# A change to a kernel

A Trainium2 kernel in Tile. Each change is traced through the code before it is run; then its result is given, and at the end why.

## The inputs

From the reference program:

~~~python
D_MODEL = 2048
BATCH = 1
SEQ = 256
DEPTH = 1
MLSTM_HEADS = 8
MLSTM_QK_DIM = 128
MLSTM_V_DIM = 256
MLSTM_QK_WIDTH = MLSTM_HEADS * MLSTM_QK_DIM
MLSTM_V_WIDTH = MLSTM_HEADS * MLSTM_V_DIM
CHUNK = 64
CONV_WIDTH = D_MODEL
CONV_GROUPS = 16
CONV_K = 3
EPS = 1e-6
SPLIT_WIDTHS = (
    MLSTM_QK_WIDTH, MLSTM_QK_WIDTH,
    MLSTM_V_WIDTH, MLSTM_V_WIDTH, MLSTM_V_WIDTH,
    MLSTM_HEADS, MLSTM_HEADS,
    CONV_WIDTH, CONV_WIDTH, CONV_WIDTH, CONV_WIDTH,
    D_MODEL, D_MODEL,
)
IN_WIDTH = sum(SPLIT_WIDTHS)
kernel_name = "hybrid_mlstm_shortconv_gated_block"
_drawn_inputs = setup_inputs
def setup_inputs(seed: int = 0) -> dict:
    key = jax.random.key(seed)
    ks = jax.random.split(key, 16)
    d = D_MODEL
    nrm = jax.random.normal
    x = nrm(ks[0], (BATCH, SEQ, d), jnp.float32)
    c = nrm(ks[1], (BATCH, d), jnp.float32)
    norm1_w = 1.0 + 0.05 * nrm(ks[2], (DEPTH, d), jnp.float32)
    w_ada = 0.3 * d ** -0.5 * nrm(ks[3], (DEPTH, d, 3 * d), jnp.float32)
    b_ada = 0.02 * nrm(ks[4], (DEPTH, 3 * d), jnp.float32)
    w_in = d ** -0.5 * nrm(ks[5], (DEPTH, d, IN_WIDTH), jnp.float32)
    b_in = 0.02 * nrm(ks[6], (DEPTH, IN_WIDTH), jnp.float32)
    offs = _split_offsets()
    f_off = offs[6]
    b_in = b_in.at[:, f_off:f_off + MLSTM_HEADS].add(jnp.linspace(3.0, 6.0, MLSTM_HEADS, dtype=jnp.float32))
    conv_w = CONV_K ** -0.5 * nrm(ks[7], (DEPTH, CONV_K, CONV_WIDTH), jnp.float32)
    headnorm_w = 1.0 + 0.05 * nrm(ks[8], (DEPTH, MLSTM_V_WIDTH), jnp.float32)
    w_proj_a = MLSTM_V_WIDTH ** -0.5 * nrm(ks[9], (DEPTH, MLSTM_V_WIDTH, d), jnp.float32)
    w_proj_b = CONV_WIDTH ** -0.5 * nrm(ks[10], (DEPTH, CONV_WIDTH, d), jnp.float32)
    w_out = d ** -0.5 * nrm(ks[11], (DEPTH, d, d), jnp.float32)
    normf_w = 1.0 + 0.05 * nrm(ks[12], (d,), jnp.float32)
    return {"x": x, "c": c, "norm1_w": norm1_w, "w_ada": w_ada, "b_ada": b_ada,
            "w_in": w_in, "b_in": b_in, "conv_w": conv_w, "headnorm_w": headnorm_w,
            "w_proj_a": w_proj_a, "w_proj_b": w_proj_b, "w_out": w_out, "normf_w": normf_w}
def setup_inputs(seed=0):
    import zlib
    import numpy as np
    out = dict(_drawn_inputs(seed))
    spreads = {}
    factors = {'norm1_w': 5.51, 'b_ada': 4.959, 'headnorm_w': 200.0}
    for name, (base, spread) in spreads.items():
        noise = np.random.default_rng([zlib.crc32(name.encode()), seed]).standard_normal(out[name].shape)
        drawn = base * np.exp(spread * noise) if base else spread * noise
        out[name] = __import__('jax').numpy.asarray(drawn.astype(out[name].dtype))
    for name, factor in factors.items():
        out[name] = (out[name] * factor).astype(out[name].dtype)
    return out
~~~

## The kernel

This version passes the check below.

~~~python
from collections import deque
from contextlib import ExitStack
import concourse.bass as bass
import concourse.tile as tile
from concourse import mybir
from concourse._compat import with_exitstack
F32 = mybir.dt.float32
F32R = mybir.dt.float32r
AF = mybir.ActivationFunctionType
ALU = mybir.AluOpType
PSUM = bass.MemoryType.PSUM
S, D, NH, DK, DV = 256, 2048, 8, 128, 256
EPS = 1e-6
VW = DV + 2
OFF = {"qk": 0, "v": 2048, "o": 4096, "z": 6144, "if": 8192, "u": 8208, "B": 10256, "C": 12304,
       "zb": 14352, "gA": 16400, "gB": 18448}
COLS = ["n1", "b_shift", "b_scale", "b_gate", "qk", "gA", "gB", "u", "B", "C", "zb", "cw0", "cw1", "cw2"]
COL = {n: 16 * i for i, n in enumerate(COLS)}
NCOL = 16 * len(COLS) + 1
ROWS = ["c", "v", "o", "z", "hn", "nf"]
SEGMENTS = [("qk", 0, 2), ("v", 0, 2), ("o", 0, 5), ("z", 0, 8), ("gA", 0, 10),
            ("qk", 2, 16), ("z", 8, 16), ("o", 5, 16), ("v", 2, 16), ("gA", 10, 16)]
ADA = (-2.5, 0.8, 0.45)
FEATURE = ("qk", "gA")
KEEP = 4
WARM = (7, 0, 4, 3, 5)
TAIL = ((0, 512), (1024, 512), (512, 256), (1536, 256), (768, 256), (1792, 256))
def units():
    for grp, k0, k1 in SEGMENTS:
        for k in range(k0, k1):
            for half in range(2):
                yield ("outer", grp, k, half)
    for i in range(2):
        yield ("if", "if", i, 0)
    for j in range(4):
        for i in range(8):
            yield ("inner", "gB", j, i)
    for j in range(4):
        for grp in ("u", "C", "B", "zb"):
            for i in range(8):
                yield ("inner", grp, j, i)
    for j in range(4):
        for grp in ("yA", "yB"):
            for i in range(8):
                yield ("inner", grp, j, i)
    for k in range(16):
        for half in range(2):
            yield ("out", "out", k, half)
UNITS = list(units())
@with_exitstack
def body(ctx: ExitStack, tc: tile.TileContext, wu, wa, xT_d, x_d, cols_d, rows_d, out_d):
    nc = tc.nc
    act, dve, pool, pe, sync = nc.scalar, nc.vector, nc.gpsimd, nc.tensor, nc.sync
    slots = ctx.enter_context(tc.tile_pool(name="slots", bufs=1))
    wp = ctx.enter_context(tc.tile_pool(name="wp", bufs=1))
    ps = ctx.enter_context(tc.tile_pool(name="ps", bufs=2, space=PSUM))
    dram = ctx.enter_context(tc.tile_pool(name="dram", bufs=1, space=bass.MemoryType.DRAM))
    ctx.enter_context(tc.manual_schedule())
    RAW, AB, HL, HD = 6, 4, 3, 2
    def slot(tag, shape, name, dt=F32):
        return slots.tile(shape, dt, name=name, tag=tag)
    def psum(tag, name):
        return ps.tile([128, 2, 512], F32, name=name, tag=tag)
    def bcast_row(name, lo=0, n=D):
        return bass.AP(tensor=rows_d.tensor, offset=rows_d.offset + ROWS.index(name) * D + lo, ap=[[0, 128], [1, n]])
    cols = slot("cols", [128, NCOL], "cols")
    ident = slot("ident", [128, 128], "ident")
    ones = slot("ones", [128, 128], "ones")
    eps_c = slot("eps", [128, 1], "eps_c")
    dummy = slot("dummy", [128, 1], "dummy")
    def col(name, i, n=1):
        return cols[:, COL[name] + i:COL[name] + i + n]
    c_b = slot("cb", [128, D], "c_b")
    xT = slot("s2", [128, 16, S], "xT")
    c_row = slot("s3", [128, D], "c_row")
    dve.memset(c_row[:, 0:1024], 0.0)
    pool.memset(c_row[:, 1024:2048], 0.0)
    dve.memset(ones, 1.0)
    dve.memset(dummy, 1.0)
    dve.memset(eps_c, EPS)
    for i in range(4):
        sync.dma_start(xT[:, 4 * i:4 * i + 4, :], xT_d[:, 4 * i:4 * i + 4, :])
        if i == 0:
            sync.dma_start(c_row[0:1, :], rows_d[ROWS.index("c"):ROWS.index("c") + 1, :])
    sync.dma_start(cols, cols_d)
    pool.affine_select(ident, ones, pattern=[[-1, 128]], compare_op=ALU.is_equal, fill=0.0, base=0,
                       channel_multiplier=1)
    identr = slot("identr", [NH, NH], "identr", F32R)
    act.activation(identr, ident[0:NH, 0:NH], AF.Copy)
    NU = len(UNITS)
    pieces = [(part, k, half) for k in range(16) for part in (1, 0) for half in range(2)]
    pieces += [(2, k, half) for k in range(16) for half in range(2)]
    stream = []
    at = [0.0] * 4
    for n in range(4, len(pieces)):
        at.append(ADA[0] if n == 4 else at[-1] + 1.0 / ADA[1 if pieces[n][0] < 2 else 2])
    nxt = 0
    for u in range(NU):
        v = max(u - HD, 0)
        need = 4 * (UNITS[v][2] + 1) if UNITS[v][0] == "outer" else 64
        while nxt < len(pieces) and (at[nxt] <= u or nxt < need):
            stream.append(("a", nxt))
            nxt += 1
        stream.append(("w", u))
    raw, head, rest, ada = {}, {}, {}, {}
    state = {"issued": 0, "done": 0, "w": 0, "a": 0}
    def issue():
        while state["issued"] < len(stream):
            what, n = stream[state["issued"]]
            if what == "w":
                if n >= state["w"] + RAW:
                    return
                raw[n] = wp.tile([128, 1024], F32, name=f"raw{n}", tag="raw", bufs=RAW)
                sync.dma_start(raw[n], wu[n])
            else:
                if n >= state["a"] + AB:
                    return
                ada[n] = wp.tile([128, 1024], F32, name=f"ada{n}", tag="ada", bufs=AB)
                part, k, half = pieces[n]
                sync.dma_start(ada[n], wa[part, k, half])
            state["issued"] += 1
    issue()
    act.activation(dummy, dummy, AF.Silu)
    warm = psum("a", "warm")
    def keep_warm(n):
        for _ in range(n):
            pe.matmul(warm[:, 0, 0:128], lhsT=ones, rhs=ones, start=True, stop=True)
    keep_warm(WARM[0])
    cps = []
    for i in range(2):
        cp = psum("g", f"c{i}")
        cps.append(cp)
        for b in range(2):
            lo = 1024 * i + 512 * b
            pe.matmul(cp[:, b, :], lhsT=ones, rhs=c_row[:, lo:lo + 512], start=True, stop=True)
    keep_warm(WARM[1])
    ssq = psum("a", "ssq")
    sqs = []
    def silu_c(j):
        act.activation(c_b[:, 1024 * j:1024 * j + 1024], cps[j].rearrange("p a n -> p (a n)"), AF.Silu)
    for i in range(4):
        sq = slot(f"s{4 + i}", [128, 4, S], f"sq{i}")
        sqs.append(sq)
        act.activation(sq, xT[:, 4 * i:4 * i + 4, :], AF.Square)
        if i % 2 == 1:
            pool.tensor_tensor(sq, sq, sqs[i - 1], op=ALU.add)
            for b in range(4):
                for t in range(2):
                    pe.matmul(ssq[:, t, 0:128], lhsT=sq[:, b, 128 * t:128 * t + 128], rhs=ones,
                              start=(i == 1 and b == 0), stop=(i == 3 and b == 3))
            keep_warm(WARM[2] if i == 1 else 0)
    silu_c(0)
    silu_c(1)
    act.activation(dummy, ones[:, 0:1], AF.Sqrt)
    rs = slot("rs", [128, 2, 1], "rs")
    rstd_b = wp.tile([128, S], F32, name="rstd_b", tag="drest", bufs=2)
    rb = psum("g", "rb")
    act.activation(rs, ssq[:, :, 0:1], AF.Sqrt, bias=eps_c, scale=1.0 / D)
    keep_warm(WARM[3])
    act.activation(dummy, warm[:, 0, 0:1], AF.Copy)
    def x_norm():
        dve.reciprocal(rs, rs)
        for t in range(2):
            dg = wp.tile([128, 128], F32, name=f"dg{t}", tag="dmat", bufs=2)
            act.activation(dg, ident, AF.Copy, scale=rs[:, t, :])
            pe.matmul(rb[:, 0, 128 * t:128 * t + 128], lhsT=ones, rhs=dg, start=(t == 0), stop=(t == 1),
                      skip_group_check=True)
        keep_warm(WARM[4])
        act.activation(rstd_b, rb[:, 0, 0:S], AF.Copy)
    bs1 = slot("bs1", [128, 16], "bs1")
    dve.tensor_scalar(bs1, cols[:, COL["b_scale"]:COL["b_scale"] + 16], 1.0, None, op0=ALU.add)
    hH = slot("s0", [128, 16, S], "hH", F32R)
    hL = slot("s1", [128, 16, S], "hL", F32R)
    acc = slot("acc", [128, 3, 16, 2], "acc")
    ab = slot("ab", [128, 2, 16], "ab")
    gate = slot("gate", [128, 16], "gate")
    def ada_piece(n):
        part, k, half = pieces[n]
        t = ada.pop(n)
        dve.scalar_tensor_tensor(t, t, 1.0, c_b[:, half * 1024:half * 1024 + 1024], op0=ALU.mult, op1=ALU.mult,
                                 accum_out=acc[:, part, k, half:half + 1])
        if n == 2:
            x_norm()
        if part == 0 and half == 1:
            a, b = ab[:, 0, k:k + 1], ab[:, 1, k:k + 1]
            dve.scalar_tensor_tensor(a, acc[:, 1, k, 0:1], bs1[:, k:k + 1], acc[:, 1, k, 1:2], op0=ALU.add, op1=ALU.add)
            dve.tensor_tensor(a, a, col("n1", k), op=ALU.mult)
            dve.scalar_tensor_tensor(b, acc[:, 0, k, 0:1], col("b_shift", k), acc[:, 0, k, 1:2], op0=ALU.add, op1=ALU.add)
            if k == 0:
                dve.tensor_tensor(xT[:, 0, :], xT[:, 0, :], rb[:, 0, 0:S], op=ALU.mult)
            if k < 15:
                pool.tensor_tensor(xT[:, k + 1, :], xT[:, k + 1, :], rstd_b, op=ALU.mult)
            act.activation(hH[:, k, :], xT[:, k, :], AF.Identity, bias=b, scale=a)
            hk = wp.tile([128, S], F32, name=f"h{k}", tag="dmat", bufs=2)
            act.activation(hk, xT[:, k, :], AF.Identity, bias=b, scale=a)
            if k == 0:
                split_head(0)
            dve.tensor_tensor(hL[:, k, :], hk, hH[:, k, :].bitcast(F32), op=ALU.subtract)
        if n == len(pieces) - 1:
            dve.tensor_tensor(gate, acc[:, 2, :, 0], acc[:, 2, :, 1], op=ALU.add)
            dve.tensor_tensor(gate, gate, cols[:, COL["b_gate"]:COL["b_gate"] + 16], op=ALU.add)
    keepH, keepL = {}, {}
    def split_head(n):
        head[n] = wp.tile([128, 1024], F32R, name=f"wh{n}", tag="wh", bufs=HL)
        dve.tensor_copy(head[n], raw[n])
    def split(n):
        kind, grp, k, half = UNITS[n]
        if kind == "out" and k >= 16 - KEEP:
            i = (k - (16 - KEEP)) * 2 + half
            head[n], rest[n] = keepH[i], keepL[i]
        else:
            if n:
                head[n] = wp.tile([128, 1024], F32R, name=f"wh{n}", tag="wh", bufs=HL)
            if kind != "if":
                rest[n] = wp.tile([128, 1024], F32R, name=f"wl{n}", tag="wl", bufs=HL)
        r = raw.pop(n)
        if n:
            act.activation(head[n], r, AF.Copy)
        if kind == "if":
            hv = head[n].rearrange("p (k c) -> p k c", k=8)[:, :, 64:128]
            rv = r.rearrange("p (k c) -> p k c", k=8)[:, :, 64:128]
            dve.tensor_tensor(hv, rv, hv.bitcast(F32), op=ALU.subtract)
            return
        dve.tensor_tensor(rest[n], r, head[n].bitcast(F32), op=ALU.subtract)
    def advance(upto):
        while state["done"] < len(stream):
            what, n = stream[state["done"]]
            if what == "w":
                if n > upto:
                    return
                split(n)
                state["w"] = n + 1
            else:
                ada_piece(n)
                state["a"] = n + 1
            state["done"] += 1
            issue()
    def mm_feature(tiles, w, j, sH, sL, k, first, last):
        wH, wL = w
        nb = 4 * len(tiles)
        def block(x):
            return x[k // 4][:, k % 4, :] if isinstance(x, list) else x[:, k, :]
        passes = ((wH, sH, first, False), (wH, sL, False, False), (wL, sH, False, last))
        for w, h, st, en in passes:
            for b in range(nb):
                o = tiles[b // 4].rearrange("p a (b n) -> p (a b) n", b=2)[:, b % 4, :]
                pe.matmul(o, lhsT=w[:, j + 128 * b:j + 128 * b + 128], rhs=block(h), start=st and b % 2 == 0,
                          stop=en and b % 2 == 1, skip_group_check=True)
    def mm_token(o, w, c0, aH, aL, k, t, first, last, banks=(0, 1)):
        wH, wL = w
        ts = slice(128 * t, 128 * t + 128)
        for a, ww, st, en in ((aH, wH, first, False), (aH, wL, False, False), (aL, wH, False, last)):
            for b in banks:
                pe.matmul(o[:, b, :], lhsT=a[:, k, ts], rhs=ww[:, c0 + 512 * b:c0 + 512 * b + 512], start=st, stop=en,
                          skip_group_check=True)
    ml = {}
    fillers = deque()
    later = deque()
    def run_fillers(n):
        for _ in range(min(n, len(fillers) + len(later))):
            (fillers or later).popleft()()
    dest = {}
    visits = {}
    def outer_begin(grp):
        if grp not in dest:
            tag = {"qk": "s3", "v": "s4", "o": "s5", "z": "s6", "gA": "s7"}[grp]
            if grp == "v":
                dest[grp] = slot(tag, [128, 2, NH, VW], "v_ext")
                dve.memset(dest[grp][:, :, :, DV:DV + 1], 1.0)
                dve.memset(dest[grp][:, :, :, DV + 1:VW], 0.0)
            elif grp in FEATURE:
                dest[grp] = slot(tag, [128, 16, S], grp)
            else:
                dest[grp] = slot(tag, [128, 2, D], grp)
        visits[grp] = visits.get(grp, 0) + 1
    def outer_evac(grp, half, tiles):
        d = dest[grp]
        for i, p in enumerate(tiles):
            if grp in FEATURE:
                b0 = half * 8 + 4 * i
                pv = p.rearrange("p a (b n) -> p (a b) n", b=2)
                if visits[grp] == 1:
                    act.activation(d[:, b0:b0 + 4, :], pv, AF.Copy)
                else:
                    dve.tensor_tensor(d[:, b0:b0 + 4, :], pv, d[:, b0:b0 + 4, :], op=ALU.add)
            else:
                if grp == "v":
                    dd = d[:, i, 4 * half:4 * half + 4, :DV]
                    pv = p.rearrange("p a (b n) -> p (a b) n", b=2)
                else:
                    dd = d[:, i, half * 1024:half * 1024 + 1024]
                    pv = p.rearrange("p a n -> p (a n)")
                if visits[grp] == 1:
                    act.activation(dd, pv, AF.Copy)
                else:
                    dve.tensor_tensor(dd, pv, dd, op=ALU.add)
    row_tiles = {}
    def row_load(row):
        def go():
            for half in range(2):
                bc = wp.tile([128, 1024], F32, name=f"{row}_{half}", tag="bc", bufs=2)
                sync.dma_start(bc, bcast_row(row, half * 1024, 1024))
                row_tiles[row, half] = bc
        return go
    def row_op(grp, row, op):
        d = dest[grp]
        def part(half, i):
            def go():
                bc = row_tiles[row, half]
                if grp == "v":
                    dd, bb = d[:, i, 4 * half:4 * half + 4, :DV], bc.rearrange("p (h n) -> p h n", h=4)
                else:
                    dd, bb = d[:, i, half * 1024:half * 1024 + 1024], bc
                dve.tensor_tensor(dd, dd, bb, op=op)
            return go
        return [part(half, i) for half in range(2) for i in range(2)]
    def activate(d, func):
        def part(i):
            return lambda: act.activation(d[:, i], d[:, i], func)
        return [part(i) for i in range(d.shape[1])]
    def idle():
        pass
    def outer_after(grp, last_visit):
        if not last_visit:
            return
        d = dest[grp]
        if grp in FEATURE:
            def biased(b):
                def go():
                    for i in (b, b + 1):
                        act.activation(d[:, i, :], d[:, i, :], AF.Sigmoid if grp == "gA" else AF.Identity, bias=col(grp, i))
                return go
            if grp == "qk":
                fillers.append(row_load("z"))
            (later if grp == "gA" else fillers).extend([biased(b) for b in range(0, 16, 2)])
            return
        parts = row_op(grp, grp, ALU.add)
        if grp == "v":
            vL = {}
            vH = slot("s2", [128, 2, NH, VW], "vH", F32R)
            ml["v"] = vH, vL
            def v_split(t, half):
                hs = slice(4 * half, 4 * half + 4)
                def go():
                    act.activation(vH[:, t, hs, :], d[:, t, hs, :], AF.Copy)
                    vL[t, half] = wp.tile([128, 4, VW], F32R, name=f"vL{t}{half}", tag="ada", bufs=AB)
                    dve.tensor_tensor(vL[t, half], d[:, t, hs, :], vH[:, t, hs, :].bitcast(F32), op=ALU.subtract)
                return go
            splits = [v_split(t, half) for half in range(2) for t in range(2)]
            fillers.extend(parts[:2] + [idle] + parts[2:] + [idle] + splits)
        elif grp == "o":
            for f in parts:
                fillers.extend([f, idle])
            fillers.append(row_load("v"))
            fillers.extend(activate(d.rearrange("p t (a n) -> p (t a) n", a=2), AF.Sigmoid))
        elif grp == "z":
            for f in parts:
                fillers.extend([f, idle])
            fillers.append(row_load("hn"))
            fillers.extend(activate(d.rearrange("p t (a n) -> p (t a) n", a=2), AF.Silu))
            for f in row_op("z", "hn", ALU.mult):
                fillers.extend([f, idle])
            fillers.append(row_load("o"))
    def gates_rows(pif):
        R = slot("cb", [NH, 8, S], "gate_rows")
        ml["R"] = R
        def row(i):
            def go():
                lo = 32 * i
                act.activation(R[:, i, :], pif[lo:lo + NH, 0, :S], AF.Identity, bias=cols[lo:lo + NH, NCOL - 1:NCOL])
                act.activation(R[:, 2 + i, :], pif[64 + lo:64 + lo + NH, 0, :S], AF.Copy)
                dve.tensor_tensor(R[:, i, :], R[:, i, :], R[:, 2 + i, :], op=ALU.add)
            return go
        fillers.extendleft([row(0), row(1)])
    def gates_math():
        R = ml["R"]
        r = [R[:, i, :] for i in range(8)]
        def one():
            dve.tensor_scalar(r[2], r[1], -1.0, None, op0=ALU.mult)
            dve.tensor_tensor(r[3], r[1], r[2], op=ALU.max)
            act.activation(r[3], r[3], AF.Exp, scale=-1.0)
        def two():
            dve.tensor_scalar(r[4], r[3], 1.0, None, op0=ALU.add)
            act.activation(r[5], r[4], AF.Ln)
            dve.tensor_scalar(r[6], r[4], -1.0, None, op0=ALU.add)
            dve.tensor_tensor(r[6], r[3], r[6], op=ALU.subtract)
            dve.reciprocal(r[7], r[4])
        def three():
            dve.tensor_tensor(r[6], r[6], r[7], op=ALU.mult)
            dve.tensor_tensor(r[5], r[5], r[6], op=ALU.add)
            dve.scalar_tensor_tensor(r[1], r[1], 0.0, r[5], op0=ALU.min, op1=ALU.subtract)
            dve.memset(r[2], 0.0)
            dve.tensor_tensor_scan(r[3], r[1], r[2], 0.0, op0=ALU.add, op1=ALU.add)
        def four():
            dve.tensor_tensor(r[0], r[0], r[3], op=ALU.subtract)
            dve.tensor_tensor_scan(r[4], r[0], r[0], 0.0, op0=ALU.max, op1=ALU.max)
            dve.tensor_scalar(r[5], r[4], -1.0, None, op0=ALU.mult)
            mr = slot("mrow", [NH, 2, S], "mrow", F32R)
            ml["mr"] = mr[:, 0, :], mr[:, 1, :]
            act.activation(mr[:, 0, :], r[5], AF.Copy)
            dve.tensor_tensor(mr[:, 1, :], r[5], mr[:, 0, :].bitcast(F32), op=ALU.subtract)
            dve.scalar_tensor_tensor(r[6], r[3], -1.0, r[4], op0=ALU.mult, op1=ALU.subtract)
        return [one, two, three, four]
    def gates_cols():
        R = ml["R"]
        pt = psum("a", "gates_t")
        for t in range(2):
            ts = slice(128 * t, 128 * t + 128)
            pe.transpose(pt[:, 0, t * 8:t * 8 + 8], R[:, 0, ts], ident[0:NH, 0:NH])
            pe.transpose(pt[:, 0, 16 + t * 8:24 + t * 8], R[:, 6, ts], ident[0:NH, 0:NH])
        gc = slot("gcols", [128, 2, 2, NH], "gcols")
        ml["a"], ml["enm"] = gc[:, 0], gc[:, 1]
        act.activation(gc[:, 0].rearrange("p t h -> p (t h)"), pt[:, 0, 0:16], AF.Copy)
        act.activation(gc[:, 1].rearrange("p t h -> p (t h)"), pt[:, 0, 16:32], AF.Exp)
        ml["ss"] = slot("ss", [128, 2, NH], "ss")
    def stage_a(h):
        qk = dest["qk"]
        ml["started"] = h + 1
        p = psum("a", f"sc{h}")
        q, k = qk[:, h, :], qk[:, NH + h, :]
        pe.matmul(p[:, 0, 0:256], lhsT=k[:, 0:128], rhs=q, start=True, stop=False, skip_group_check=True)
        pe.matmul(p[:, 0, 256:384], lhsT=k[:, 128:256], rhs=q[:, 128:256], start=False, stop=True, skip_group_check=True)
        pick = identr[:, h:h + 1].to_broadcast([NH, 128])
        pe.matmul(p[:, 1, 0:256], lhsT=pick, rhs=ml["mr"][0], start=True, stop=False)
        pe.matmul(p[:, 1, 0:256], lhsT=pick, rhs=ml["mr"][1], start=False, stop=True)
        ml["p", h] = p
    def stage_b1(h):
        p = ml["p", h]
        d = wp.tile([128, 3, 128], F32, name=f"d{h}", tag="dmat", bufs=2)
        df = d.rearrange("p a n -> p (a n)")
        for lo, hi, t in ((0, 256, 0), (256, 384, 1)):
            dve.tensor_scalar(df[:, lo:hi], p[:, 1, 128 * t:256], ml["a"][:, t, h:h + 1], 0.0, op0=ALU.add, op1=ALU.min)
        act.activation(df, df, AF.Exp)
        pool.affine_select(d[:, 0:3:2, :], d[:, 0:3:2, :], pattern=[[0, 2], [1, 128]], compare_op=ALU.is_ge,
                           fill=0.0, base=0, channel_multiplier=-1)
        ml["d", h] = d
    def stage_b2(h):
        p = ml.pop(("p", h))
        df = ml["d", h].rearrange("p a n -> p (a n)")
        dve.scalar_tensor_tensor(df, p[:, 0, 0:384], DK ** -0.5, df, op0=ALU.mult, op1=ALU.mult)
        dH = wp.tile([128, 3, 128], F32R, name=f"dh{h}", tag="dhead", bufs=2)
        dL = wp.tile([128, 3, 128], F32R, name=f"dl{h}", tag="drest", bufs=2)
        act.activation(dH, ml["d", h], AF.Copy)
        ml["d", h] = dH, dL, ml["d", h]
    def stage_b3(h):
        dH, dL, d = ml["d", h]
        dve.tensor_tensor(dL, d, dH.bitcast(F32), op=ALU.subtract)
        ml["d", h] = dH, dL
    def stage_c(h):
        dH, dL = ml.pop(("d", h))
        vH, vL = ml["v"]
        p = psum("a", f"num{h}")
        for t in range(2):
            terms = []
            for s in range(t + 1):
                vh, vl = vH[:, s, h, :], vL[s, h // 4][:, h % 4, :]
                terms += [(dH[:, t + s, :], vh), (dH[:, t + s, :], vl), (dL[:, t + s, :], vh)]
            for i, (d, v) in enumerate(terms):
                pe.matmul(p[:, t, :VW], lhsT=d, rhs=v, start=(i == 0), stop=(i == len(terms) - 1))
        ml["n", h] = p
    def stage_d(h):
        p = ml.pop(("n", h))
        o = dest["o"]
        dn = wp.tile([128, 2, 1], F32, name=f"dn{h}", tag="dn", bufs=2)
        den = p[:, :, DV:DV + 1]
        dve.scalar_tensor_tensor(dn, den, -1.0, ml["enm"][:, :, h:h + 1], op0=ALU.mult, op1=ALU.max)
        dve.tensor_tensor(dn, den, dn, op=ALU.max)
        dve.reciprocal(dn, dn)
        for t in range(2):
            ov = o[:, t, h * DV:h * DV + DV]
            dve.scalar_tensor_tensor(ov, p[:, t, :DV], dn[:, t, :], ov, op0=ALU.mult, op1=ALU.mult)
    def stage_s(h):
        o = dest["o"]
        junk = wp.tile([128, 2, DV], F32, name=f"sq_{h}", tag="bc", bufs=2)
        for t in range(2):
            act.activation(junk[:, t, :], o[:, t, h * DV:h * DV + DV], AF.Square, accum_out=ml["ss"][:, t, h:h + 1])
    def stage_e():
        ss = ml["ss"]
        act.activation(ss, ss, AF.Sqrt, bias=eps_c, scale=1.0 / DV)
        dve.reciprocal(ss, ss)
    def stage_y(h):
        o, z, ss = dest["o"], dest["z"], ml["ss"]
        for t in range(2):
            c = slice(h * DV, h * DV + DV)
            dve.scalar_tensor_tensor(o[:, t, c], o[:, t, c], ss[:, t, h:h + 1], z[:, t, c], op0=ALU.mult, op1=ALU.mult)
    def stage_t(i):
        o = dest["o"]
        if i == 0:
            ml["haH"] = slot("s3", [128, 16, S], "haH", F32R)
            ml["haL"] = []
        p = psum("a", f"yt{i}")
        pv = p.rearrange("p a (b n) -> p (a b) n", b=2)
        for b in range(4):
            for t in range(2):
                kb = 4 * i + b
                pe.transpose(pv[:, b, 128 * t:128 * t + 128], o[:, t, 128 * kb:128 * kb + 128], ident)
        hh, ll = ml["haH"][:, 4 * i:4 * i + 4, :], wp.tile([128, 4, S], F32R, name=f"haL{i}", tag="ada", bufs=AB)
        ml["haL"].append(ll)
        act.activation(hh, pv, AF.Copy)
        dve.tensor_tensor(ll, pv, hh.bitcast(F32), op=ALU.subtract)
        if i == 3:
            ml["x"] = slot("s5", [128, 2, D], "x_res")
            sync.dma_start(ml["x"], x_d.rearrange("(t p) d -> p t d", p=128))
    def queue_mlstm():
        def heads(*calls):
            live = [(f, h) for f, h in calls if 0 <= h < NH]
            def go():
                for f, h in live:
                    f(h)
            return go
        fillers.extend(gates_math())
        fillers.extend([idle, idle, gates_cols])
        for i in range(NH + 3):
            fillers.append(heads((stage_s, i - 4), (stage_b1, i - 1)))
            fillers.append(heads((stage_b2, i - 1), (stage_d, i - 3), (stage_b3, i - 1)))
            fillers.append(heads((stage_c, i - 2), (stage_a, i)))
        fillers.append(lambda: (stage_s(NH - 1), stage_e()))
        def y2(i):
            return lambda: (stage_y(i), stage_y(i + 1))
        def yt(i):
            return lambda: stage_t(i)
        fillers.extend([y2(0), y2(2), yt(0), y2(4), yt(1), y2(6), yt(2), idle, yt(3)])
    hb = {}
    def operands(grp):
        if grp == "yA":
            return ml["haH"], ml["haL"]
        if grp == "yB":
            return hb["H"], hb["L"]
        return hH, hL
    def inner_evac(grp, j, p):
        pv = p.rearrange("p a (b n) -> p (a b) n", b=2)
        blocks = [4 * j + b for b in range(4)]
        js = slice(4 * j, 4 * j + 4)
        if grp == "gB":
            if j == 0:
                hb["g"] = slot("s4", [128, 16, S], "gB")
            g = hb["g"][:, js, :]
            for b in range(4):
                act.activation(g[:, b, :], pv[:, b, :], AF.Identity, bias=col("gB", blocks[b]))
        elif grp == "u":
            if j == 0:
                hb["cv"] = slot("cb", [128, 2, 4, S], "conv_tmp")
            u = hb["cv"][:, 0]
            for b in range(4):
                act.activation(u[:, b, :], pv[:, b, :], AF.Identity, bias=col("u", blocks[b]))
        elif grp == "C":
            cu = wp.tile([128, 4, S + 2], F32, name=f"cu{j}", tag="bc", bufs=2)
            u, y = hb["cv"][:, 0], hb["cv"][:, 1]
            pool.memset(cu[:, :, 0:2], 0.0)
            for b in range(4):
                dve.scalar_tensor_tensor(cu[:, b, 2:], pv[:, b, :], col("C", blocks[b]), u[:, b, :],
                                         op0=ALU.add, op1=ALU.mult)
            def conv(b):
                def go():
                    dve.tensor_scalar(y[:, b, :], cu[:, b, 0:S], col("cw0", blocks[b]), None, op0=ALU.mult)
                    dve.scalar_tensor_tensor(y[:, b, :], cu[:, b, 1:S + 1], col("cw1", blocks[b]), y[:, b, :],
                                             op0=ALU.mult, op1=ALU.add)
                    dve.scalar_tensor_tensor(y[:, b, :], cu[:, b, 2:S + 2], col("cw2", blocks[b]), y[:, b, :],
                                             op0=ALU.mult, op1=ALU.add)
                return go
            fillers.extend([conv(b) for b in range(4)])
        elif grp == "B":
            y = hb["cv"][:, 1]
            for b in range(4):
                dve.scalar_tensor_tensor(y[:, b, :], pv[:, b, :], col("B", blocks[b]), y[:, b, :],
                                         op0=ALU.add, op1=ALU.mult)
        elif grp == "zb":
            sz, y = hb["cv"][:, 0], hb["cv"][:, 1]
            for b in range(4):
                act.activation(sz[:, b, :], pv[:, b, :], AF.Silu, bias=col("zb", blocks[b]))
            if j == 0:
                hb["H"] = slot("s2", [128, 16, S], "hbH", F32R)
                hb["L"] = slot("s6", [128, 16, S], "hbL", F32R)
            def one():
                dve.tensor_tensor(y, y, sz, op=ALU.mult)
            def two():
                act.activation(hb["H"][:, js, :], y, AF.Copy)
                dve.tensor_tensor(hb["L"][:, js, :], y, hb["H"][:, js, :].bitcast(F32), op=ALU.subtract)
            fillers.extend([one, two])
        elif grp == "yA":
            g = dest["gA"][:, js, :]
            dve.tensor_tensor(g, pv, g, op=ALU.mult)
        elif grp == "yB":
            g = hb["g"][:, js, :]
            dve.tensor_tensor(g, pv, g, op=ALU.mult)
            if j == 0:
                hb["mH"] = slot("s0", [128, 16, S], "mH", F32R)
                hb["mL"] = slot("s1", [128, 16, S], "mL", F32R)
            a = dest["gA"][:, js, :]
            def merge():
                dve.tensor_tensor(g, g, a, op=ALU.add)
            def merge_split():
                act.activation(hb["mH"][:, js, :], g, AF.Copy)
                dve.tensor_tensor(hb["mL"][:, js, :], g, hb["mH"][:, js, :].bitcast(F32), op=ALU.subtract)
            fillers.extend([merge, merge_split])
    fin = {}
    def out_prepare():
        for i, tag in enumerate(("s2", "s6")):
            t = slot(tag, [128, 4, 1024], f"keepH{i}", F32R)
            for b in range(4):
                keepH[4 * i + b] = t[:, b, :]
        for i, tag in enumerate(("s3", "s4")):
            t = slot(tag, [128, 4, 1024], f"keepL{i}", F32R)
            for b in range(4):
                keepL[4 * i + b] = t[:, b, :]
    def gate_broadcast():
        row = dram.tile([16, 128], F32, name="gate_row")
        sync.dma_start(row.rearrange("k p -> p k"), gate)
        fin["gate_b"] = slot("cb", [128, D], "gate_b")
        sync.dma_start(fin["gate_b"], bass.AP(tensor=row.tensor, offset=row.offset, ap=[[0, 128], [1, D]]))
    def norm_weights():
        for i in range(2):
            fin["nf", i] = wp.tile([128, 1024], F32, name=f"nf{i}", tag="ada", bufs=AB)
            sync.dma_start(fin["nf", i], bcast_row("nf", 1024 * i, 1024))
    def out_evac(t, lo, n, p):
        if "r" not in fin:
            fin["r"] = slot("s7", [128, 2, D], "r")
            fin["ss"] = slot("fss", [128, 2, 4], "fss")
            fin["ssl"] = slot("fssl", [128, 4], "fssl")
            fin["tot"] = slot("tot", [128, 2, 1], "tot")
        cs = slice(lo, lo + n)
        r, x = fin["r"][:, t, cs], ml["x"][:, t, cs]
        dve.tensor_tensor(r, p, fin["gate_b"][:, cs], op=ALU.mult)
        dve.tensor_tensor(r, r, x, op=ALU.add)
        if n == 512:
            ss = fin["ss"][:, t, lo // 512:lo // 512 + 1]
        else:
            i = TAIL.index((lo, n)) - len(TAIL) + 4
            ss = fin["ssl"][:, i:i + 1]
        act.activation(x, r, AF.Square, accum_out=ss)
        if not t or lo < 1536:
            pool.tensor_tensor(r, r, norm_row(lo, n), op=ALU.mult)
    def norm_row(lo, n):
        return fin["nf", lo // 1024][:, lo % 1024:lo % 1024 + n]
    def out_partial(step):
        ss, sl = fin["ss"][:, 1, :], fin["ssl"]
        if step == 0:
            dve.tensor_scalar(ss[:, 1:2], ss[:, 0:1], ss[:, 2:3], sl[:, 0:1], op0=ALU.add, op1=ALU.add)
        else:
            dve.tensor_scalar(ss[:, 1:2], ss[:, 1:2], sl[:, 1:2], sl[:, 2:3], op0=ALU.add, op1=ALU.add)
            dve.tensor_scalar(ss[:, 3:4], ss[:, 1:2], 1.0 / D, EPS, op0=ALU.mult, op1=ALU.add)
    def out_root(t):
        tot = fin["tot"][:, t, :]
        if t == 0:
            dve.tensor_reduce(tot, fin["ss"][:, t, :], axis=mybir.AxisListType.X, op=ALU.add)
            act.activation(tot, tot, AF.Sqrt, bias=eps_c, scale=1.0 / D)
        else:
            act.activation(tot, fin["ssl"][:, 3:4], AF.Sqrt, bias=fin["ss"][:, t, 3:4], scale=1.0 / D)
    def out_finish(t, chunks):
        tot = fin["tot"][:, t, :]
        if 0 in chunks:
            dve.reciprocal(tot, tot)
        for c in chunks:
            cs = slice(512 * c, 512 * c + 512)
            r = fin["r"][:, t, cs]
            if t and c == 3:
                dve.scalar_tensor_tensor(r, r, tot, norm_row(512 * c, 512), op0=ALU.mult, op1=ALU.mult)
            elif c % 2 == 0:
                dve.tensor_scalar(r, r, tot, None, op0=ALU.mult)
            else:
                act.activation(r, r, AF.Copy, scale=tot)
            sync.dma_start(out_d[128 * t:128 * t + 128, cs], r)
    cur = {}
    n_visits = {}
    for g, _, _ in SEGMENTS:
        n_visits[g] = n_visits.get(g, 0) + 1
    for n, (kind, grp, k, half) in enumerate(UNITS):
        if kind == "out" and k == 0 and half == 0:
            norm_weights()
            fillers.append(lambda: act.activation(dummy, ones[:, 0:1], AF.Sqrt))
        if kind == "out" and n + HD >= NU - 2 * KEEP and not keepH:
            out_prepare()
        advance(n + HD)
        if kind == "outer":
            seg = next(s for s in SEGMENTS if s[0] == grp and s[1] <= k < s[2])
            first, last = k == seg[1], k == seg[2] - 1
            if first:
                if half == 0:
                    outer_begin(grp)
                tag = "ga"[half]
                cur[half] = [psum(tag, f"{grp}{k}{half}{i}") for i in range(2)]
            w = (head.pop(n), rest.pop(n))
            if grp in FEATURE:
                mm_feature(cur[half], w, 0, hH, hL, k, first, last)
            else:
                for t in range(2):
                    mm_token(cur[half][t], w, 0, hH, hL, k, t, first, last)
            if last:
                outer_evac(grp, half, cur[half])
                if half == 1:
                    outer_after(grp, visits[grp] == n_visits[grp])
            run_fillers(1)
        elif kind == "if":
            w = head.pop(n)
            if k == 0:
                cur["if"] = psum("g", "if")
            o = cur["if"][:, 0, :S]
            for b in range(8):
                kk = 8 * k + b
                c = slice(128 * b, 128 * b + 128)
                pe.matmul(o, lhsT=w[:, c], rhs=hH[:, kk, :], start=(kk == 0), stop=False)
                pe.matmul(o, lhsT=w[:, c], rhs=hL[:, kk, :], start=False, stop=(kk == 15))
            if k == 1:
                gates_rows(cur["if"])
                queue_mlstm()
            run_fillers(1)
        elif kind == "inner":
            if half == 0:
                cur["g"] = psum("g", f"{grp}{k}")
            w = (head.pop(n), rest.pop(n))
            sH, sL = operands(grp)
            mm_feature([cur["g"]], w, 0, sH, sL, 2 * half, half == 0, False)
            mm_feature([cur["g"]], w, 512, sH, sL, 2 * half + 1, False, half == 7)
            if half == 7:
                while fillers and grp == "u" and k == 0 and ml["started"] < NH:
                    run_fillers(1)
                if grp == "B" or (grp == "u" and k > 0):
                    run_fillers(len(fillers))
                if grp == "yA" and k == 0:
                    run_fillers(len(fillers) + len(later))
                inner_evac(grp, k, cur["g"])
                if grp == "gB" and k == 3:
                    for j in range(4):
                        gv = hb["g"][:, 4 * j:4 * j + 4, :]
                        later.append(lambda gv=gv: act.activation(gv, gv, AF.Sigmoid))
                if grp == "yA" and k == 2:
                    fillers.append(gate_broadcast)
            run_fillers(0 if grp == "gB" and half == 7 and k == 2 else 1)
        else:
            if k == 0:
                for t in range(2):
                    cur[t, half] = psum("ga"[t], f"out{t}{half}")
            w = (head[n], rest[n])
            kept = k >= 16 - KEEP
            mm_token(cur[0, half], w, 0, hb["mH"], hb["mL"], k, 0, k == 0, k == 15)
            if kept:
                if k == 15:
                    for b in range(2):
                        out_evac(0, 1024 * half + 512 * b, 512, cur[0, half][:, b, :])
            else:
                mm_token(cur[1, half], w, 0, hb["mH"], hb["mL"], k, 1, k == 0, False)
                head.pop(n)
                rest.pop(n)
            run_fillers(len(fillers) if kept else 1)
    for lo, n in TAIL:
        half, c0 = divmod(lo, 1024)
        b, at_b = divmod(c0, 512)
        p = cur[1, half][:, b, at_b:at_b + n]
        for k in range(16 - KEEP, 16):
            u = NU - 2 * (16 - k) + half
            for a, w in ((hb["mH"], head[u]), (hb["mH"], rest[u]), (hb["mL"], head[u])):
                pe.matmul(p, lhsT=a[:, k, 128:256], rhs=w[:, c0:c0 + n], start=False,
                          stop=k == 15 and w is head[u] and a is hb["mL"], skip_group_check=True)
        out_evac(1, lo, n, p)
        if (lo, n) == TAIL[0]:
            out_root(0)
        elif (lo, n) in TAIL[2:4]:
            out_finish(0, (0, 1) if (lo, n) == TAIL[2] else (2, 3))
        if (lo, n) in (TAIL[3], TAIL[5]):
            out_partial(TAIL.index((lo, n)) - 3)
    out_root(1)
    out_finish(1, (0, 2, 1, 3))
def kernel(**inputs):
    import numpy as np
    import concourse.bacc as _bacc
    import concourse.tile as _tile
    from concourse.bass_utils import run_bass_kernel_spmd as _run
    a = {k: np.asarray(v) for k, v in inputs.items()}
    w_in, wpa, wpb, w_out = a["w_in"][0], a["w_proj_a"][0], a["w_proj_b"][0], a["w_out"][0]
    b_in = a["b_in"][0]
    w_if = np.zeros((D, 128), w_in.dtype)
    for lo in (0, 64):
        w_if[:, lo:lo + NH] = w_in[:, OFF["if"]:OFF["if"] + NH]
        w_if[:, lo + 32:lo + 32 + NH] = w_in[:, OFF["if"] + NH:OFF["if"] + 2 * NH]
    def unit(kind, grp, k, half):
        if kind == "outer":
            c = OFF[grp] + 1024 * half
            return w_in[128 * k:128 * k + 128, c:c + 1024]
        if kind == "out":
            return w_out[128 * k:128 * k + 128, 1024 * half:1024 * half + 1024]
        if kind == "if":
            return w_if[1024 * k:1024 * k + 1024].reshape(8, 128, 128).transpose(1, 0, 2).reshape(128, 1024)
        src, c = {"yA": (wpa, 0), "yB": (wpb, 0)}.get(grp, (w_in, OFF.get(grp)))
        blk = src[256 * half:256 * half + 256, c + 512 * k:c + 512 * k + 512]
        return blk.reshape(2, 128, 512).transpose(1, 0, 2).reshape(128, 1024)
    wu = np.stack([unit(*u) for u in UNITS])
    wa = np.ascontiguousarray(a["w_ada"][0].T).reshape(3, 16, 128, 2, 1024).transpose(0, 1, 3, 2, 4)
    x = a["x"][0]
    xT = np.ascontiguousarray(x.T).reshape(16, 128, S).transpose(1, 0, 2)
    def c16(v):
        return v.reshape(-1, 128).T
    b_ada = a["b_ada"][0]
    parts = {"n1": a["norm1_w"][0], "b_shift": b_ada[0:D], "b_scale": b_ada[D:2 * D], "b_gate": b_ada[2 * D:],
             "cw0": a["conv_w"][0, 0], "cw1": a["conv_w"][0, 1], "cw2": a["conv_w"][0, 2]}
    bif = np.zeros((128, 1), b_in.dtype)
    bif[0:NH, 0] = b_in[OFF["if"]:OFF["if"] + NH]
    bif[32:32 + NH, 0] = b_in[OFF["if"] + NH:OFF["if"] + 2 * NH]
    cols = np.concatenate([c16(parts[n] if n in parts else b_in[OFF[n]:OFF[n] + D]) for n in COLS] + [bif], axis=1)
    rows = np.stack([a["c"][0], b_in[OFF["v"]:OFF["v"] + D], b_in[OFF["o"]:OFF["o"] + D],
                     b_in[OFF["z"]:OFF["z"] + D], a["headnorm_w"][0], a["normf_w"]])
    arrays = {"wu": wu, "wa": wa, "xT": xT, "x": x, "cols": cols, "rows": rows}
    arrays = {k: np.ascontiguousarray(v) for k, v in arrays.items()}
    nc = _bacc.Bacc("TRN2", target_bir_lowering=False, num_devices=1, dynamic_dma_scratch_size=1024)
    aps = [nc.dram_tensor(k, v.shape, mybir.dt.from_np(v.dtype), kind="ExternalInput").ap() for k, v in arrays.items()]
    aps.append(nc.dram_tensor("out", (S, D), F32, kind="ExternalOutput").ap())
    with _tile.TileContext(nc) as tc:
        body(tc, *aps)
    r = _run(nc, [arrays], core_ids=[0])
    return r.results[0]["out"].reshape(1, S, D)
~~~

## The check

Each version is built for the chip and then run in the instruction-level simulator with its race detector on. The run must end, and the outputs must be finite and agree with the reference within bounds. A version can fail by a data race, a semaphore race, a deadlock, NaN or inf, wrong values, a read of memory that it has not written, or a refusal by the build. The simulator fills memory that was never written with NaN and refuses most reads of bytes that still belong to an earlier tile. Tile gives a tile its slot at its first write; tiles of one tag take their slots in the order in which the code first writes them, while other ready work may be reordered; a deadlock over slots is found when the kernel is built. The race detector takes semaphore waits and drains, with what follows from them, as order. Queue order serves between TensorE's matmuls and transposes, except in the row-tile case below; on another engine it does not order a compute instruction's write after an earlier compute instruction's read, whatever the distance. It also counts as data races, when nothing orders them, two engines on one PSUM bank and 32-partition quadrant, reads included; two matmuls from different row tiles of one tiling mode into one bank and quadrant; and two Pool instructions in which different Q7 cores both read or both write the same 16 partitions, the cores being counted from each operand's start partition. A wait on an engine's compute instruction covers its earlier compute instructions. Most reads of SBUF or PSUM bytes last written under another tensor's name are refused, padding included.

## Change 1, to the kernel above

~~~diff
--- before.py
+++ after.py
@@ -18,18 +18,20 @@
 COL = {n: 16 * i for i, n in enumerate(COLS)}
 NCOL = 16 * len(COLS) + 1
 ROWS = ["c", "v", "o", "z", "hn", "nf"]
-SEGMENTS = [("qk", 0, 2), ("v", 0, 2), ("o", 0, 5), ("z", 0, 8), ("gA", 0, 10),
-            ("qk", 2, 16), ("z", 8, 16), ("o", 5, 16), ("v", 2, 16), ("gA", 10, 16)]
-ADA = (-2.5, 0.8, 0.45)
+SEGMENTS = [(("qk", "v"), 0, 2), (("o",), 0, 4), (("z",), 0, 7), (("gA",), 0, 10),
+            (("qk",), 2, 16), (("z",), 7, 16), (("o",), 4, 16), (("v",), 2, 16), (("gA",), 10, 16)]
+ADA_FIRST = (2.0, 3.0, 4.0, 4.0)
+ADA = (0.82, 0.45)
 FEATURE = ("qk", "gA")
 KEEP = 4
-WARM = (7, 0, 4, 3, 5)
+WARM = (4, 8, 4, 8, 8)
 TAIL = ((0, 512), (1024, 512), (512, 256), (1536, 256), (768, 256), (1792, 256))
 def units():
-    for grp, k0, k1 in SEGMENTS:
+    for grps, k0, k1 in SEGMENTS:
         for k in range(k0, k1):
-            for half in range(2):
-                yield ("outer", grp, k, half)
+            for grp in grps:
+                for half in range(2):
+                    yield ("outer", grp, k, half)
     for i in range(2):
         yield ("if", "if", i, 0)
     for j in range(4):
@@ -72,16 +74,13 @@
         return cols[:, COL[name] + i:COL[name] + i + n]
     c_b = slot("cb", [128, D], "c_b")
     xT = slot("s2", [128, 16, S], "xT")
-    c_row = slot("s3", [128, D], "c_row")
-    dve.memset(c_row[:, 0:1024], 0.0)
-    pool.memset(c_row[:, 1024:2048], 0.0)
+    c_row = slot("s3", [1, D], "c_row")
     dve.memset(ones, 1.0)
     dve.memset(dummy, 1.0)
     dve.memset(eps_c, EPS)
+    sync.dma_start(c_row, rows_d[ROWS.index("c"):ROWS.index("c") + 1, :])
     for i in range(4):
         sync.dma_start(xT[:, 4 * i:4 * i + 4, :], xT_d[:, 4 * i:4 * i + 4, :])
-        if i == 0:
-            sync.dma_start(c_row[0:1, :], rows_d[ROWS.index("c"):ROWS.index("c") + 1, :])
     sync.dma_start(cols, cols_d)
     pool.affine_select(ident, ones, pattern=[[-1, 128]], compare_op=ALU.is_equal, fill=0.0, base=0,
                        channel_multiplier=1)
@@ -93,7 +92,7 @@
     stream = []
     at = [0.0] * 4
     for n in range(4, len(pieces)):
-        at.append(ADA[0] if n == 4 else at[-1] + 1.0 / ADA[1 if pieces[n][0] < 2 else 2])
+        at.append(ADA_FIRST[n - 4] if n < 8 else at[-1] + 1.0 / ADA[0 if pieces[n][0] < 2 else 1])
     nxt = 0
     for u in range(NU):
         v = max(u - HD, 0)
@@ -132,25 +131,22 @@
         cps.append(cp)
         for b in range(2):
             lo = 1024 * i + 512 * b
-            pe.matmul(cp[:, b, :], lhsT=ones, rhs=c_row[:, lo:lo + 512], start=True, stop=True)
+            pe.matmul(cp[:, b, :], lhsT=ones[0:1, :], rhs=c_row[:, lo:lo + 512], start=True, stop=True)
     keep_warm(WARM[1])
     ssq = psum("a", "ssq")
-    sqs = []
     def silu_c(j):
         act.activation(c_b[:, 1024 * j:1024 * j + 1024], cps[j].rearrange("p a n -> p (a n)"), AF.Silu)
+    silu_c(0)
+    silu_c(1)
     for i in range(4):
         sq = slot(f"s{4 + i}", [128, 4, S], f"sq{i}")
-        sqs.append(sq)
         act.activation(sq, xT[:, 4 * i:4 * i + 4, :], AF.Square)
-        if i % 2 == 1:
-            pool.tensor_tensor(sq, sq, sqs[i - 1], op=ALU.add)
-            for b in range(4):
-                for t in range(2):
-                    pe.matmul(ssq[:, t, 0:128], lhsT=sq[:, b, 128 * t:128 * t + 128], rhs=ones,
-                              start=(i == 1 and b == 0), stop=(i == 3 and b == 3))
-            keep_warm(WARM[2] if i == 1 else 0)
-    silu_c(0)
-    silu_c(1)
+        for b in range(4):
+            for t in range(2):
+                pe.matmul(ssq[:, t, 0:2], lhsT=sq[:, b, 128 * t:128 * t + 128], rhs=ones[:, 0:2],
+                          start=(i == 0 and b == 0), stop=(i == 3 and b == 3))
+        if i < 3:
+            keep_warm(WARM[2])
     act.activation(dummy, ones[:, 0:1], AF.Sqrt)
     rs = slot("rs", [128, 2, 1], "rs")
     rstd_b = wp.tile([128, S], F32, name="rstd_b", tag="drest", bufs=2)
@@ -162,13 +158,15 @@
         dve.reciprocal(rs, rs)
         for t in range(2):
             dg = wp.tile([128, 128], F32, name=f"dg{t}", tag="dmat", bufs=2)
-            act.activation(dg, ident, AF.Copy, scale=rs[:, t, :])
+            if t == 0:
+                act.activation(dg, ident, AF.Copy, scale=rs[:, t, :])
+            else:
+                dve.tensor_scalar(dg, ident, rs[:, t, :], None, op0=ALU.mult)
             pe.matmul(rb[:, 0, 128 * t:128 * t + 128], lhsT=ones, rhs=dg, start=(t == 0), stop=(t == 1),
                       skip_group_check=True)
         keep_warm(WARM[4])
         act.activation(rstd_b, rb[:, 0, 0:S], AF.Copy)
     bs1 = slot("bs1", [128, 16], "bs1")
-    dve.tensor_scalar(bs1, cols[:, COL["b_scale"]:COL["b_scale"] + 16], 1.0, None, op0=ALU.add)
     hH = slot("s0", [128, 16, S], "hH", F32R)
     hL = slot("s1", [128, 16, S], "hL", F32R)
     acc = slot("acc", [128, 3, 16, 2], "acc")
@@ -179,6 +177,8 @@
         t = ada.pop(n)
         dve.scalar_tensor_tensor(t, t, 1.0, c_b[:, half * 1024:half * 1024 + 1024], op0=ALU.mult, op1=ALU.mult,
                                  accum_out=acc[:, part, k, half:half + 1])
+        if n == 1:
+            dve.tensor_scalar(bs1, cols[:, COL["b_scale"]:COL["b_scale"] + 16], 1.0, None, op0=ALU.add)
         if n == 2:
             x_norm()
         if part == 0 and half == 1:
@@ -186,23 +186,19 @@
             dve.scalar_tensor_tensor(a, acc[:, 1, k, 0:1], bs1[:, k:k + 1], acc[:, 1, k, 1:2], op0=ALU.add, op1=ALU.add)
             dve.tensor_tensor(a, a, col("n1", k), op=ALU.mult)
             dve.scalar_tensor_tensor(b, acc[:, 0, k, 0:1], col("b_shift", k), acc[:, 0, k, 1:2], op0=ALU.add, op1=ALU.add)
-            if k == 0:
-                dve.tensor_tensor(xT[:, 0, :], xT[:, 0, :], rb[:, 0, 0:S], op=ALU.mult)
-            if k < 15:
-                pool.tensor_tensor(xT[:, k + 1, :], xT[:, k + 1, :], rstd_b, op=ALU.mult)
-            act.activation(hH[:, k, :], xT[:, k, :], AF.Identity, bias=b, scale=a)
-            hk = wp.tile([128, S], F32, name=f"h{k}", tag="dmat", bufs=2)
-            act.activation(hk, xT[:, k, :], AF.Identity, bias=b, scale=a)
+            xk = xT[:, k, :]
+            dve.scalar_tensor_tensor(xk, xk, a, rb[:, 0, 0:S] if k == 0 else rstd_b, op0=ALU.mult, op1=ALU.mult)
             if k == 0:
                 split_head(0)
-            dve.tensor_tensor(hL[:, k, :], hk, hH[:, k, :].bitcast(F32), op=ALU.subtract)
+            act.activation(hH[:, k, :], xk, AF.Identity, bias=b)
+            dve.scalar_tensor_tensor(hL[:, k, :], xk, b, hH[:, k, :].bitcast(F32), op0=ALU.add, op1=ALU.subtract)
         if n == len(pieces) - 1:
             dve.tensor_tensor(gate, acc[:, 2, :, 0], acc[:, 2, :, 1], op=ALU.add)
             dve.tensor_tensor(gate, gate, cols[:, COL["b_gate"]:COL["b_gate"] + 16], op=ALU.add)
     keepH, keepL = {}, {}
     def split_head(n):
         head[n] = wp.tile([128, 1024], F32R, name=f"wh{n}", tag="wh", bufs=HL)
-        dve.tensor_copy(head[n], raw[n])
+        act.activation(head[n], raw[n], AF.Copy)
     def split(n):
         kind, grp, k, half = UNITS[n]
         if kind == "out" and k >= 16 - KEEP:
@@ -662,8 +658,9 @@
             sync.dma_start(out_d[128 * t:128 * t + 128, cs], r)
     cur = {}
     n_visits = {}
-    for g, _, _ in SEGMENTS:
-        n_visits[g] = n_visits.get(g, 0) + 1
+    for grps, _, _ in SEGMENTS:
+        for g in grps:
+            n_visits[g] = n_visits.get(g, 0) + 1
     for n, (kind, grp, k, half) in enumerate(UNITS):
         if kind == "out" and k == 0 and half == 0:
             norm_weights()
@@ -672,21 +669,21 @@
             out_prepare()
         advance(n + HD)
         if kind == "outer":
-            seg = next(s for s in SEGMENTS if s[0] == grp and s[1] <= k < s[2])
+            seg = next(s for s in SEGMENTS if grp in s[0] and s[1] <= k < s[2])
             first, last = k == seg[1], k == seg[2] - 1
             if first:
                 if half == 0:
                     outer_begin(grp)
                 tag = "ga"[half]
-                cur[half] = [psum(tag, f"{grp}{k}{half}{i}") for i in range(2)]
+                cur[grp, half] = [psum(tag, f"{grp}{k}{half}{i}") for i in range(2)]
             w = (head.pop(n), rest.pop(n))
             if grp in FEATURE:
-                mm_feature(cur[half], w, 0, hH, hL, k, first, last)
+                mm_feature(cur[grp, half], w, 0, hH, hL, k, first, last)
             else:
                 for t in range(2):
-                    mm_token(cur[half][t], w, 0, hH, hL, k, t, first, last)
+                    mm_token(cur[grp, half][t], w, 0, hH, hL, k, t, first, last)
             if last:
-                outer_evac(grp, half, cur[half])
+                outer_evac(grp, half, cur[grp, half])
                 if half == 1:
                     outer_after(grp, visits[grp] == n_visits[grp])
             run_fillers(1)
~~~

### Trace

1. Diff, hunk by hunk.
 - SEGMENTS now holds tuples of groups; the first is `(("qk", "v"), 0, 2)`. The o/z splits move to 4 and 7. ADA, ADA_FIRST and WARM are retimed, and `units()` interleaves groups inside each k.
 - `c_row` becomes [1, D] on tag s3; two memsets go and its DMA moves first.
 - `at` takes four explicit values for pieces 4 to 7.
 - The c matmuls contract over one partition. `silu_c` moves up. Pool's adds of squares go, `ssq` shrinks to two columns, and the keep_warm counts change.
 - `dg1` moves to VectorE, and `bs1` moves into `ada_piece(1)`.
 - `hH`/`hL` come from a scaled `xk`, with no `hk` tile on tag dmat. The Pool multiplies go.
 - `split_head` moves to ScalarE.
 - The outer loop keys its PSUM tiles by `cur[grp, half]`.

2. c row. `c_row` is written whole by one DMA, and `rhs=c_row[:, lo:lo+512]` with `lhsT=ones[0:1, :]` reads only partition 0 of each. Does dropping the memsets leave unwritten bytes in the read? No: [1, 2048] is fully loaded. The product broadcasts c to 128 rows, the same value the zero-padded sum gave. The later s3 tile, `qk`, is written by the evacuation before it is read.

3. Sum of squares. `ssq[:, t, 0:2]`, with t in bank 0 or 1, has start at i=0, b=0 and stop at i=3, b=3. Each bank gets 16 matmuls, 4 per i. keep_warm writes `warm`, another tile and other banks, so its `start=True` clears nothing of ssq. The reader, `ssq[:, :, 0:1]`, is inside columns 0 and 1. The squares, sq0 to sq3, sit on s4 to s7 and are each read once by PE. This closes.

4. Moved `bs1`. It is written at n=1; its first read is at part 0, half 1, k=0. Pieces for k=0 run (1,0), (1,1), (0,0), (0,1), so n=3 is the first reader. Written in time.

5. x_norm and h. At n=2 `rs` is inverted; dg0 (ScalarE) and dg1 (VectorE) read `ident` and the per-partition `rs`. At n=3, `xk = xk*a*rb`, one PSUM tensor input plus a [P,1] scalar: legal. Then `hH = xk + b` rounded, and `hL = (xk + b) - hH`. The old form was `x*rstd*a + b`, so the algebra matches. For k≥1 `rstd_b` replaces rb; ScalarE wrote it in x_norm. `split_head(0)` reads raw[0], issued before. This closes.

6. Stream. For u=0..5, v ≤ 3 has k=0, so need=4; at u=6 v=4 has k=1, so need=8. Pieces 4, 5, 6 and 7 enter at u=2, 3, 4 and 4, ahead of the unit that needs k=1. AB=4 and RAW=6 gate `issue()` by return only. No index is skipped.

7. The unit order. First trips: n=0 qk k0 h0; 1 qk k0 h1; 2 v k0 h0; 3 v k0 h1; 4 qk k1 h0; 5 qk k1 h1; 6 v k1 h0; 7 v k1 h1. Each first visit runs `cur[grp, half] = [psum(tag, ...) for i in range(2)]` with `tag = "ga"[half]`. A psum tile is [128, 2, 512] fp32, 4 KiB per partition, two banks. The pool has `bufs=2`, so tag g has two slots (4 banks) and tag a two slots (4 banks), which is all 8 banks.

8. Hand run of slots. Before n=0, g has held c0, c1 and rb; `silu_c` and the rb readers come before n=0, so both g slots free up. n=0 writes both g slots (8 blocks of 256 columns over two tiles). n=1 writes both a slots; warm and ssq had their last uses in x_norm and `rs`. At n=0 and n=1, `last = k == seg[2] - 1` is false (0 against 1), so nothing is evacuated. n=2 is v k0 h0 with `first` true: two more g tiles, first written by `mm_token`. Both g slots belong to qk h0, whose remaining accesses are the n=4 matmuls and `outer_evac` at n=4.

9. Is there another release of those slots before n=2? In the old order qk k=0 and k=1 filled n=0..3, so evacuation at n=2 and n=3 preceded v's first matmul at n=4. The new order removes exactly that. The v write at n=2 waits on the qk h0 evacuation, which waits on the matmuls of n=4, which stand behind n=2 on TensorE. The cycle closes.

10. Could reordering of ready work lift n=4 over n=2? Head tags have HL=3: head 3 reuses head 0's slot and head 4 reuses head 1's, both freed by n=0 and n=1. So n=4's operands could in principle be ready, and its evacuation would then free g for n=2. That needs TensorE work emitted out of the written order, while the body enters `tc.manual_schedule()`, whose name points to the written order being kept. Its implementation is not shown. With order kept, there is no way out: 16 banks of open accumulation are asked of 8.

11. Remaining places. The `n_visits` loop over tuples still gives two visits to each group. `grp in s[0]` tests tuple membership and finds the right segment. Segments o 0-4/4-16 and z 0-7/7-16 cover 16 each, one group at a time, so their tiles evacuate before the next group. The `v_ext` memsets at n=2 land on s4, after sq0's readers. ScalarE's `split_head` writes F32R as the other heads do.

12. Weighing. The arithmetic and first writes close. The interleaved first segment holds qk's four PSUM tiles open while v asks for four more of the same two tags, and qk can only close behind v on TensorE. This is met at the third unit and does not depend on timing when written order holds. The forecast is a slot deadlock found at build; the only escape would be a scheduler that hoists n=4.

Verdict before the run: it deadlocks (chance of passing: 10 in 100).

### Result

The version deadlocked.

~~~text
DeadlockException: Deadlock detected!
Tile v000_342 (needed by I-344, InstMatmult from kernel.py::250) is waiting for a slot of tag 'g' of pool 'ps' (bufs=2); all of that tag's slots are held by qk000_261, qk001_262.
Tile wh5_356 (needed by I-358, InstActivation from kernel.py::214) is waiting for a slot of tag 'wh' of pool 'wp' (bufs=3); all of that tag's slots are held by wh2_251, wh3_287, wh4_333.
Tile ada12_361 (needed by I-362, InstDMACopy from kernel.py::119) is waiting for a slot of tag 'ada' of pool 'wp' (bufs=4); all of that tag's slots are held by ada10_292, ada11_303, ada8_247, ada9_256.
If the tiles on a line above must be live at the same time, raise bufs= for their tag or give some of them another tag.
  line 803, in kernel: with _tile.TileContext(nc) as tc:
~~~

## Trying a fix

Steps 8 and 9 found it: v000_342 waits for tag g, both slots (bufs=2) held by qk000_261 and qk001_262, because of `(("qk", "v"), 0, 2)`. The repair can evacuate qk before v starts; one k per group does so and keeps the interleaved order.

~~~diff
--- before.py
+++ after.py
@@ -19,6 +19,6 @@
 NCOL = 16 * len(COLS) + 1
 ROWS = ["c", "v", "o", "z", "hn", "nf"]
-SEGMENTS = [(("qk", "v"), 0, 2), (("o",), 0, 4), (("z",), 0, 7), (("gA",), 0, 10),
-            (("qk",), 2, 16), (("z",), 7, 16), (("o",), 4, 16), (("v",), 2, 16), (("gA",), 10, 16)]
+SEGMENTS = [(("qk", "v"), 0, 1), (("o",), 0, 4), (("z",), 0, 7), (("gA",), 0, 10),
+            (("qk",), 1, 16), (("z",), 7, 16), (("o",), 4, 16), (("v",), 1, 16), (("gA",), 10, 16)]
 ADA_FIRST = (2.0, 3.0, 4.0, 4.0)
 ADA = (0.82, 0.45)
~~~

With k=0 both `first` and `last`, each half of qk is evacuated before v's tiles of its tag are written, so two slots per tag suffice. The second visits start at 1, and every group still covers 16 blocks in two visits. The unit order shifts o ahead of k=1 of qk and v, but `need` follows UNITS. The remaining risk is a second fault in the retimed opening that the deadlock hid; it looks small. Chance of passing: 88 in 100.

The patched version passed the check.

The patched version passed, which confirms that closing qk before v opens suffices; it was not run on a chip. The patch cures the fault. It gives up the alternation: "keeps the interleaved order" is false, since k=1 of qk and of v now falls in their second visits, and with one k two single-group segments would yield the same order. The other hunks passed only together, none tested alone.

## Why change 1 failed

The rule that decides the case is Tile's: a tile gets its slot at its first write and waits while all slots of its tag are held. The two tiles of one half of an open group fill its tag, because `psum(tag, ...)` is called twice with `tag = "ga"[half]` and pool `ps` has `bufs=2`. Before the change each segment held one group, so its evacuation was written before the next group's first matmul.

On a chip. The build stops while the instructions are being ordered, so no program exists and nothing reaches a chip.

The trace in hindsight. The forecast was right, and by the true cause. Steps 8 and 9 decided it, and they hold. Recounted: eight tiles of two banks make 16 against 8; need is 4 up to u=5 and 8 at u=6; each ssq bank gets 16 matmuls.

Step 10 rested on the unprinted `manual_schedule()`; the result settles that unit 4 was not lifted ahead. Its remark that head 4 could get a slot agrees with `wh4` among the holders. The changes outside `SEGMENTS`, such as the one-row `c_row`, the moved `bs1` and the `cur[grp, half]` keys, stay in the patched version.

To carry over. When a loop order is changed so that two accumulation groups alternate, count the PSUM tiles open per tag against `bufs`; where the count is above `bufs`, check that the first group's evacuation does not need matmuls written after the second group's first write.
